# A change to a kernel

A Trainium2 kernel in Tile for eight cores. Each change is traced through the code before it is run; then its result is given, and at the end why.

## The inputs

From the reference program:

~~~python
D_MODEL = 1024
BATCH = 1
SEQ = 256
DEPTH = 2
CHUNK = 64
Q_BLOCK = 128
HEAD_DIM = 64
EPS = 1e-6
NEG_INF = -1e30
A_HEADS = 8
A_KV_HEADS = 2
A_GROUP = A_HEADS // A_KV_HEADS
A_WINDOW = 128
A_WIN_CHUNKS = A_WINDOW // CHUNK
B_HEADS = 8
IDX_HEADS = 8
IDX_DIM = 32
TOPK_MAX = 256
C_HEADS = 8
C_Q_LORA = 384
C_KV_LORA = 256
C_NOPE = 64
C_ROPE = 32
C_V = 64
ROPE_BASE = 10000.0
NUM_BUCKETS = 32
MAX_DISTANCE = 128
N_BRANCH = 3
BRANCH_W = A_HEADS * HEAD_DIM
XA_HEADS = 4
XA_HEAD_DIM = D_MODEL // XA_HEADS
N_MEM = 256
D_FF = 3584
N_EXPERTS = 8
TOP_K_EXPERTS = 2
IN_SPLITS = (A_HEADS * HEAD_DIM, A_KV_HEADS * HEAD_DIM, A_KV_HEADS * HEAD_DIM,
             B_HEADS * HEAD_DIM, HEAD_DIM, HEAD_DIM,
             IDX_HEADS * IDX_DIM, IDX_DIM, IDX_HEADS,
             C_Q_LORA, C_KV_LORA, C_ROPE,
             N_BRANCH * D_MODEL)
IN_COLS = sum(IN_SPLITS)
kernel_name = "chunk_causal_hybrid_gated_mixers_moe"
~~~

The reference program's inputs, by name, type and shape, before any split over the cores:

~~~text
x: bfloat16 [1, 256, 1024]
mem: bfloat16 [1, 256, 1024]
rel_bias: bfloat16 [32, 16]
norm_mix: bfloat16 [2, 1024]
w_in: bfloat16 [2, 1024, 5448]
sinks: bfloat16 [2, 8]
mla_q_norm: bfloat16 [2, 384]
mla_kv_norm: bfloat16 [2, 256]
mla_w_uq: bfloat16 [2, 384, 768]
mla_w_ukv: bfloat16 [2, 256, 1024]
w_branch: bfloat16 [2, 3, 512, 1024]
w_out: bfloat16 [2, 1024, 1024]
norm_xa: bfloat16 [2, 1024]
norm_mem: bfloat16 [2, 1024]
xa_wq: bfloat16 [2, 1024, 1024]
xa_wkv: bfloat16 [2, 1024, 2048]
xa_wo: bfloat16 [2, 1024, 1024]
norm_ffn: bfloat16 [2, 1024]
ffn_w_gu: bfloat16 [1, 1024, 7168]
ffn_w_down: bfloat16 [1, 3584, 1024]
moe_w_router: bfloat16 [1, 1024, 8]
moe_b_router: bfloat16 [1, 8]
moe_w_gu: bfloat16 [1, 8, 1024, 7168]
moe_w_down: bfloat16 [1, 8, 3584, 1024]
final_norm: bfloat16 [1024]
~~~

## The kernel

This version passes the check below. Parts that the changes do not touch are left out, as marked.

~~~python
import contextlib
import ml_dtypes
import numpy as np
import concourse.bass as bass
from concourse import mybir
AF = mybir.ActivationFunctionType
ALU = mybir.AluOpType
AX = mybir.AxisListType
BF = mybir.dt.bfloat16
F32 = mybir.dt.float32
FR = mybir.dt.float32r
GROUPS = [list(range(8))]
# ... lines 13 to 16 left out
D = 1024
S = 256
# ... lines 19 to 41 left out
def _consts():
# ... lines 43 to 67 left out
    mm = np.zeros((128, 9), np.float32)
# ... lines 69 to 77 left out
    hs = np.zeros((128, 256), np.float32)
# ... lines 79 to 83 left out
    pos = np.arange(128)
# ... lines 85 to 97 left out
def kernel(tc, ins, outs):
# ... lines 99 to 102 left out
    vpid = nc.vector.partition_id()
# ... lines 104 to 120 left out
    ):
        wp = stack.enter_context(tc.sbuf_pool(name="wts", bufs=1))
        kp = stack.enter_context(tc.sbuf_pool(name="work", bufs=1))
        ld = nc.sync.dma_start
        def mmt(shape, dt=F32, name="mm"):
            return pm.tile(shape, dt, name="mm", tag="mm")
        def tpt(shape, dt=BF):
            return pt.tile(shape, dt, name="tp", tag="tp")
        def sst(shape, dt=F32):
            return pt.tile(shape, dt, name="ss", tag="ss")
        mm = nc.tensor.matmul
        tr = nc.tensor.transpose
        V = nc.vector
        ACT = nc.scalar
        def allgather(dst, src, pat="R p f -> S p R f"):
            with tc.collective(replica_groups=GROUPS, shared_outs=[dst], sems=1) as cc:
                (recv,) = cc.sems
                inc = cc.remote_dma_broadcast_einops(dst, src, remote_sem=recv, repeat=pat)
                cc.wait_inc(recv, inc, acquire=[dst])
        def alltoall(dst, src, pat="R p S f -> S p R f"):
            with tc.collective(replica_groups=GROUPS, shared_outs=[dst], sems=1) as cc:
                (recv,) = cc.sems
                inc = cc.remote_dma_broadcast_einops(dst, src, remote_sem=recv, rearrange=pat)
                cc.wait_inc(recv, inc, acquire=[dst])
        ones = cp.tile([128, 128], BF, name="ones")
# ... lines 146 to 153 left out
        cbf = cp.tile([128, 128 + 128 + 224 + 64 + 128 + 128], BF, name="cbf")
        ACT.dma_start(out=cbf[:], in_=C["bf"][:, :])
        ident, jrev = cbf[:, 0:128], cbf[:, 128:256]
# ... lines 157 to 169 left out
        for s in QS:
            lo, hi = max(89 * s, 40), min(89 * s + 89, 424)
            pieces.append((s, s, lo - 89 * s + 32, hi - lo, "q", lo - 40))
        for s in KS:
            lo, hi = max(89 * s, 424), min(89 * s + 89, 680)
# ... lines 175 to 204 left out
        def load_win(l, part):
            src = ins["w_in"][l].rearrange("(k p) m -> p k m", p=128)
            st = 2 if l else 8
# ... lines 208 to 247 left out
        def prep_mla(l):
# ... lines 249 to 258 left out
            nc.gpsimd.tensor_mul(w2[:, :, 128:192], w2b[:, :, 64:128], gk.to_broadcast([128, 4, 64]))
            yield
        def load_merge(l):
            st = 2 if l else 8
            w = wp.tile([128, 8, 128], BF, name="wbac")
            ldk(w[0:64], ins["w_branch"][l, 1].rearrange("(r p) m -> p r m", p=64), st)
            ldk(w[64:128], ins["w_branch"][l, 2].rearrange("(r p) m -> p r m", p=64), st)
            wb = wp.tile([64, 8, 128], BF, name="wbb")
            ldk(wb[:], ins["w_branch"][l, 0].rearrange("(r p) m -> p r m", p=64), st)
# ... lines 268 to 276 left out
        def load_xo(l):
            wo = wp.tile([128, 8, 128], BF, name="wxo")
            ldk(wo[:], ins["xa_wo"][l].rearrange("(k p) m -> p k m", p=128), 2 if l else 8)
            W["xo"] = wo
        def load_gu():
            w = mp.tile([128, 8, 896], BF, name="wgu", tag="wmoe", bufs=2)
            src = ins["ffn_w_gu"][0].rearrange("(k p) m -> p k m", p=128)
            for k in range(8):
                ld(out=w[:, k, 0:448], in_=src[:, k, bass.ds(pid * 448, 448)])
                ld(out=w[:, k, 448:896], in_=src[:, k, bass.ds(pid * 448 + FF, 448)])
            W["gu"] = w
        def load_dn():
            wd = mp.tile([112, 8, 4, 128], BF, name="wdn", tag="wmd")
            for r in range(8):
                src = ins["ffn_w_down"][0, 448 * r : 448 * r + 448].rearrange("(p j) m -> p j m", j=4)
                for j in range(0, 4, 2):
                    ld(out=wd[:, r, j : j + 2], in_=src[:, j : j + 2])
# ... lines 294 to 296 left out
        def gate(ap):
            n = ngate[0]
            ngate[0] += 1
            ld(out=cells[0:1, n : n + 1], in_=ap)
# ... lines 301 to 305 left out
        pidone = cp.tile([128, 8], F32, name="pidone")
# ... lines 307 to 309 left out
        ld(out=cm[:], in_=C["mask"][:, :])
        ld(out=cf[:], in_=C["f"][:, :])
        ld(out=pmrow[:], in_=C["pm"][bass.ds(pid, 1), :])
        ld(out=pidone[:], in_=C["one"][bass.ds(pid, 1), :].partition_broadcast(128))
        ld(out=xmine[:], in_=ins["x"][0][:, bass.ds(pid * 128, 128)].rearrange("(t p) d -> p t d", p=128))
        ps = tpt([128, 128], F32)
        for i in range(30):
            if i == 20:
                mm(ps[:, 0:64], ones[:], ones[:, bass.ds(tpid, 64)], start=True, stop=True)
            mm(ps[:], ones[:], ones[:], start=True, stop=True)
        mm(ps[:], ones[:], ones[:], start=True, stop=True)
        gps = tpt([128, 16])
        tr(gps[:], gna[:], ident[0:16, 0:16])
# ... lines 323 to 329 left out
        def drain(g):
            for _ in g:
                pass
        def warm(n, w=512):
            ps = tpt([128, 512], F32)
            for _ in range(n):
                mm(ps[:, 0:w], ones[:], cbf[:, 0:w] if w > 128 else ones[:], start=True, stop=True)
# ... lines 337 to 342 left out
        def spread(cols, n, evict):
# ... lines 344 to 346 left out
            ps = sst([128, 128 * n])
            for t in range(n):
                for h in range(2):
                    mm(
                        ps[:, 128 * t : 128 * t + 128],
                        hl[:, h, t : t + 1].to_broadcast([128, 128]),
                        ident,
# ... lines 354 to 357 left out
        def spread_rb(rt):
            rb = kp.tile([128, S], F32, name="rb")
            spread(rt[:], 2, lambda ps: ACT.copy(rb[:], ps[:]))
            return rb
        def attend(qs, ks, vs, extra, dst, sink=False, fine=False, norm=None, late=None, alloc=sst):
            norm = norm or ACT.mul
# ... lines 364 to 366 left out
            for t in range(2):
                nk = 128 * (t + 1)
                ps[t] = alloc([128, nk])
                ex = extra(t)
                mm(ps[t][:], qs[:, 128 * t : 128 * t + 128], ks[:, 0:nk], start=True, stop=False)
                for i, (l_, r_) in enumerate(ex):
                    mm(ps[t][:], l_, r_, start=False, stop=(late is None and i == len(ex) - 1))
            yield
            if late:
                for t in range(2):
                    ex = late(t)
                    for i, (l_, r_) in enumerate(ex):
                        mm(ps[t][:], l_, r_, start=False, stop=(i == len(ex) - 1))
                yield
            es = {}
            for t in range(2):
                nm[t] = kp.tile([128, 1], F32, name="nm", bufs=4)
                V.tensor_reduce(nm[t][:], ps[t][:], axis=AX.X, op=ALU.max, negate=True)
# ... lines 385 to 390 left out
                ACT.activation(p[t][:, 0:nk], ps[t][:], AF.Exp, bias=nm[t][:], accum_out=sm[t][:])
                if sink:
                    es[t] = kp.tile([128, 1], F32, name="es", bufs=2)
                    ACT.activation(es[t][:], W["sink"][:], AF.Exp, bias=nm[t][:])
# ... lines 395 to 405 left out
            for t in range(2):
                nb = t + 1
                pT[t] = kp.tile([128, 2, 128], pdt, name="pT%d" % fine, bufs=2)
                if fine:
                    ptp = mmt([128, 2, 128])
                    pad(ptp[:].rearrange("p b f -> p (b f)"), 0 if t else 8)
                    for b in range(nb):
                        mm(ptp[:, b], p[t][:, 128 * b : 128 * b + 128], identr[:], start=True, stop=True)
                else:
                    ptp = tpt([128, 2, 128])
                    for b in range(nb):
                        tr(ptp[:, b], p[t][:, 128 * b : 128 * b + 128], ident)
# ... lines 418 to 420 left out
            for t in range(2):
                po = (mmt if fine else tpt)([64, 128], F32)
                for b in range(t + 1):
                    mm(po[:], vs(b), pT[t][:, b], start=(b == 0), stop=(b == t))
                ACT.copy(dst[:, 128 * t : 128 * t + 128], po[:])
                yield
        def update(pss, scale):
            V.scalar_tensor_tensor(xres[:], pss, scale, xres[:], op0=ALU.mult, op1=ALU.add)
# ... lines 429 to 431 left out
        def gather_x(g, lo=True, fill=None, nfill=100, nwarm=0):
            n = S if lo else S // 2
            pay = kp.tile([128, n + 2], F32, name="pay%d" % n)
            hi = pay[:, 0 : S // 2].bitcast(BF)
            sqp = kp.tile([128, S], BF, name="sqp")
            ACT.activation(sqp[:], xres[:], AF.Square)
            V.tensor_scalar_mul(hi, xres[:], gown[:, g : g + 1])
            if lo:
                V.scalar_tensor_tensor(
                    pay[:, S // 2 : S].bitcast(BF), xres[:], gown[:, g : g + 1], hi, op0=ALU.mult, op1=ALU.subtract
                )
            ps = tpt([128, 2], F32)
            for t in range(2):
                mm(ps[:, t : t + 1], sqp[:, 128 * t : 128 * t + 128], onesd[:, 0:1], start=True, stop=True)
            V.tensor_scalar_add(pay[:, n : n + 2], ps[:], EPS / 8)
            nx = cp.tile([128, 8, n + 2], F32, name="nx", tag="nx")
            allgather(nx[:], pay[:])
            drainfill(fill, nfill)
            if nwarm:
                warm(nwarm)
            rt = cp.tile([128, 2], F32, name="rt", bufs=3)
            V.reduce_sum(rt[:], nx[:, :, n : n + 2].rearrange("p r t -> p t r"), axis=AX.X)
            nc.gpsimd.tensor_tensor(rt[:], rt[:], mhalf[:, 0:2], op=ALU.pow)
            return nx[:, :, 0 : S // 2].bitcast(BF), nx[:, :, S // 2 : S].bitcast(BF) if lo else None, rt
# ... lines 456 to 467 left out
        xT, xL = nx[:, :, 0 : S // 2].bitcast(BF), nx[:, :, S // 2 : S].bitcast(BF)
        rt = cp.tile([128, 2], F32, name="rt", bufs=3)
        junk = kp.tile([128, D], BF, name="junk", tag="sq")
        def load_mem():
            mtok = mp.tile([128, 2, D], BF, name="mtok", tag="wmd")
            ld(out=mtok[:], in_=ins["mem"][0].rearrange("(t p) d -> p t d", p=128))
            W["mtok"] = mtok
        def load_wkv(l):
            wkv = mp.tile([128, 8, 512], BF, name="wkv", tag="wmd")
            src = ins["xa_wkv"][l].rearrange("(k p) m -> p k m", p=128)
            ldk(wkv[:, :, 0:256], src[:, :, bass.ds((pid // 2) * 256, 256)], 2 if l else 8)
            ldk(wkv[:, :, 256:512], src[:, :, bass.ds((pid // 2) * 256 + 1024, 256)], 2 if l else 8)
            W["wkv", l] = wkv
        def setup_bias():
            ps = sst([2, 512])
            mm(ps[:], tab[:], oh[:], start=True, stop=True)
            V.tensor_copy(grow[:], ps[:])
            ld(out=gdr[:], in_=grow[:])
        def setup_ba():
            for b in range(2):
                base = gdr[b : b + 1, 0:256]
                ap = bass.AP(tensor=base.tensor, offset=base.offset, ap=[[1, 128], [1, 256]])
                ld(out=toep[:, b], in_=ap)
            nc.gpsimd.tensor_add(ba[:, 0:128], toep[:, 0, 128:256], cm[:, 384:512])
            nc.gpsimd.tensor_add(ba[:, 128:384], toep[:, 0], cm[:, 512:768])
        ps_t1 = mmt([128, S])
        def t1(k):
            mm(ps_t1[:], W["in", 0, 0][:, k], xT[:, k], start=(k == 0), stop=False)
            mm(ps_t1[:], W["in", 0, 0][:, k], xL[:, k], start=False, stop=(k == 7))
        wr = cp.tile([128, 8, 8], BF, name="wr")
        br = cp.tile([128, 8], BF, name="br")
        iot = cp.tile([128, 256], F32, name="iot")
        tps = {}
        dmy = sst([128, 512])
        def pad(ps, n, w=256):
            for _ in range(n):
                mm(ps[:, 0:w], ones[:, 0 : ps.shape[0]], cbf[:, 0:w], start=True, stop=True)
        def xtr(k):
            tps[k] = ps = (mmt([128, 2, 128], BF) if k in (2, 3, 4) else (sst if k == 7 else tpt)([128, 2, 128], BF))
            for t in range(2):
                tr(ps[:, t], xtok[:, t, 128 * k : 128 * k + 128], ident)
        for k in range(5):
            xtr(k)
        pad(dmy, 3)
        V.tensor_copy(tab[:].unsqueeze(2), tab16[:].rearrange("p (t h) -> p t h", t=2)[:, :, bass.ds(vpid, 1)])
        for k in range(8):
            psf = tps[k][:].rearrange("p t f -> p (t f)")
            if k in (0, 4):
                ACT.activation(junk[:], xtok[:, k // 4], AF.Square, accum_out=rt[:, k // 4 : k // 4 + 1])
            if k in (0, 1, 4):
                V.tensor_scalar_mul(xT[:, k], psf, gmix[:, k : k + 1])
            else:
                ACT.mul(xT[:, k], psf, gmix[:, k : k + 1])
            V.scalar_tensor_tensor(xL[:, k], psf, gmix[:, k : k + 1], xT[:, k], op0=ALU.mult, op1=ALU.subtract)
            if k == 5:
                V.tensor_scalar(rt[:], rt[:], 1.0 / 1024, EPS, op0=ALU.mult, op1=ALU.add)
                nc.gpsimd.tensor_tensor(rt[:], rt[:], mhalf[:, 0:2], op=ALU.pow)
            if k < 3:
                xtr(k + 5)
            if k >= 2:
                t1(k - 2)
                pad(dmy, 2)
# ... lines 530 to 534 left out
        pad(dmy, 2)
        t1(7)
        pad(dmy, 6)
        def setup_late():
            V.tensor_copy(omask[:], mmask)
            V.tensor_copy(sel2[:], selb_)
            V.tensor_copy(identr[:], ident)
# ... lines 542 to 546 left out
            ps = tpt([128, 2, 128])
            for t in range(2):
                tr(ps[:, t], xmine[:, t], ident)
            V.tensor_copy(xres[:], ps[:].rearrange("p t f -> p (t f)"))
            yield
            gps = tpt([128, 128])
            tr(gps[:], gn[:], ident)
            V.tensor_copy(gcol[:], gps[:])
            V.tensor_copy(
                gown[:].unsqueeze(2), gcol[:, 0:64].rearrange("p (j k) -> p j k", k=8)[:, :, bass.ds(vpid, 1)]
# ... lines 557 to 559 left out
        def mem_prep():
# ... lines 561 to 563 left out
            junk = kp.tile([128, D], BF, name="junk", tag="sq")
# ... lines 565 to 569 left out
            for k in range(8):
                ps = tpt([128, 2, 128])
                for t in range(2):
                    tr(ps[:, t], mtok[:, t, 128 * k : 128 * k + 128], ident)
                ACT.copy(memT[:, k], ps[:].rearrange("p t f -> p (t f)"))
                yield
            V.tensor_scalar(mrt[:], mrt[:], 1.0 / 1024, EPS, op0=ALU.mult, op1=ALU.add)
# ... lines 577 to 579 left out
            spread(mrt[:], 2, lambda ps: ACT.copy(mrb[:], ps[:]))
            W["mrb"] = mrb
            yield
        def mem_hi(l):
            W["hl", l] = hl = mp.tile([128, 2, 8, S], BF, name="memhl", tag="wmoe", bufs=2)
            for k in range(8):
                ACT.mul(hl[:, 0, k], W["memT"][:, k], gcol[:, 32 + 8 * l + k : 33 + 8 * l + k])
                yield
        def mem_lo(l):
            hl = W["hl", l]
            for k in range(8):
                g = gcol[:, 32 + 8 * l + k : 33 + 8 * l + k]
                V.scalar_tensor_tensor(
                    hl[:, 1, k], W["memT"][:, k], g, hl[:, 0, k], op0=ALU.mult, op1=ALU.subtract
                )
                yield
        def mem_kv(l):
# ... lines 597 to 609 left out
            def vmm(b):
                ps = mmt([128, S])
                for k in range(8):
                    mm(ps[:], hl[:, 0, k, 128 * b : 128 * b + 128], wkv[:, k, 256:512], start=(k == 0), stop=(k == 7))
                ACT.mul(vm[:, b], ps[:], mrt[:, b : b + 1])
            if l == 1:
                for b in range(2):
                    ps = mmt([128, S])
# ... lines 618 to 624 left out
            k0 = mmt([128, S])
# ... lines 626 to 632 left out
            k1 = mmt([128, S])
# ... lines 634 to 640 left out
        GU, DN = {}, {}
        def moe_gu(c, pool=None, paced=False):
            gsrc = ins["moe_w_gu"][0, 0].rearrange("(k p) (g f) -> p k g f", p=128, g=2)
            wg = (pool or mp).tile([128, 8, 2, 512], BF, name="wmoe", tag="wmoe", bufs=2)
            for g in range(2):
                if paced:
                    for k in range(8):
                        for h in range(0, 512, 256):
                            f = 512 * c + h
                            ld(out=wg[:, k, g, h : h + 256], in_=gsrc[:, k, g, f : f + 256])
                            yield
                else:
                    for k in range(0, 8, 4):
                        ld(out=wg[:, k : k + 4, g], in_=gsrc[:, k : k + 4, g, 512 * c : 512 * c + 512])
            GU[c] = wg
        def moe_dn(j0, n, tag="wmd", pool=None, bufs=3, paced=False):
            if tag == "wmd":
                wd = (pool or mp).tile([128, 4, D], BF, name="wmd", tag=tag, bufs=bufs)
            else:
                wd = wnp.tile([128, 3, D], BF, name=tag, tag=tag)
            st = 512 if paced else D
            for j in range(n):
                r0 = 128 * (j0 + j)
                for h in range(0, D, st):
                    ld(out=wd[:, j, h : h + st], in_=ins["moe_w_down"][0, 0, r0 : r0 + 128, h : h + st])
                    yield
                DN[j0 + j] = wd[:, j]
# ... lines 668 to 673 left out
        def project(l):
            win1 = W["in", l, 1]
            W["qT"], W["kT"] = qT, kT = kp.tile([128, S], BF, name="qT"), kp.tile([128, S], BF, name="kT")
            for dst, c0, sc in ((qT, 0, 0.125), (kT, 128, 1.0)):
                ps = mmt([128, S])
                for k in range(8):
                    mm(ps[:], win1[:, k, c0 : c0 + 128], xT[:, k], start=(k == 0), stop=(k == 7))
                V.scalar_tensor_tensor(dst[:], ps[:], sc, rb[:], op0=ALU.mult, op1=ALU.mult)
                yield
            W["vab"] = vab = kp.tile([128, 2, 128], BF, name="vab")
            for t in range(2):
                ps = mmt([128, 128])
                for k in range(8):
                    mm(ps[:], xT[:, k, 128 * t : 128 * t + 128], win1[:, k, 256:384], start=(k == 0), stop=(k == 7))
                ACT.mul(vab[:, t], ps[:], rt[:, t : t + 1])
# ... lines 689 to 702 left out
        def gates(l):
            win2 = W["in", l, 2]
            W["gt"] = gt = kp.tile([128, 3, S], F32, name="gz")
            for j in range(3):
                ps = (mmt if l and j == 0 else sst)([128, S])
                for k in range(8):
                    mm(ps[:], win2[:, k, 128 * j : 128 * j + 128], xT[:, k], start=(k == 0), stop=(k == 7))
                    if k == 3:
                        yield
                ACT.copy(gt[:, j], ps[:])
# ... lines 713 to 716 left out
        def index(SH):
            iwT = kp.tile([8, 32], F32, name="iwT")
            iq = kp.tile([64, 8, 32], F32, name="iq")
            V.tensor_copy(iq[32:64], SH[0:32, :, bass.ds(vpid * 32, 32)])
            V.tensor_copy(iwT[:], SH[64:72, 0, bass.ds(vpid * 32, 32)])
            pl = [mmt([128, S]), mmt([128, S])]
            pad(pl[0][:], 0 if W["l"] else 12)
# ... lines 724 to 731 left out
            pw = tpt([128, 2, 32], F32)
# ... lines 733 to 739 left out
            V.tensor_mul(e4w[:], pw[:], e4.unsqueeze(1).to_broadcast([128, 2, 32]))
            yield
            ps = mmt([32, S])
            pad(ps[:], 0 if W["l"] else 3)
            mm(ps[:], ones[0:1, 0:32], pmrow[:], start=True, stop=False)
# ... lines 745 to 749 left out
            for i in range(8):
                m8 = kp.tile([32, 8], F32, name="m8", bufs=2)
                V.max(m8[:], cur[:])
                V.match_replace(sc[i % 2][:], m8[:], cur[:], GONE)
# ... lines 754 to 756 left out
            V.tensor_scalar(dm[:], cur[:], -2e38, NEG, op0=ALU.is_gt, op1=ALU.mult)
        qcs = float((384.0 / 96.0) ** 0.5)
        def mla(SH):
# ... lines 760 to 764 left out
            ps = tpt([128, 4], F32)
# ... lines 766 to 776 left out
            pq = mmt([128, S])
            for i, k in enumerate(QS):
                mm(pq[:], w1[:, k], SR[:, k], start=(i == 0), stop=(i == 4))
            pk = mmt([128, S])
            for i, k in enumerate(KS):
                mm(pk[:], w2[:, i, 0:128], SR[:, k], start=(i == 0), stop=(i == 3))
            pv = mmt([128, 2, 64])
# ... lines 784 to 794 left out
            def evict(ps):
                ACT.mul(Mk[0:64], ps[0:64, 256:512], 16.0)
                hold.append(ps)
            spread(rr[:], 4, evict)
            rr16 = kp.tile([128, 2], F32, name="rr16")
            ACT.mul(rr16[:], rr[:, 2:4], 16.0)
            vC = kp.tile([128, 2, 64], FR, name="vC")
            for t in range(2):
                ACT.mul(vC[:, t], pv[:, t], rr16[:, t : t + 1])
# ... lines 804 to 806 left out
            V.scalar_tensor_tensor(csq[:], hold[0][:, 0:256], qcs, CS, op0=ALU.mult, op1=ALU.mult)
            yield
            pk = mmt([128, S])
            mm(pk[:], sel2[:], kt[:], start=True, stop=True)
            kC = kp.tile([128, S], FR, name="kC")
            ACT.copy(kC[:], pk[:])
# ... lines 813 to 815 left out
            yield from attend(
# ... lines 817 to 819 left out
                lambda t: [(ident, cm[:, 0:128] if t == 0 else cm[:, 128:384])],
# ... lines 821 to 824 left out
        for l in range(2):
# ... lines 826 to 831 left out
            else:
                ps = mmt([128, S])
                for k in range(8):
                    mm(ps[:], win0[:, k], xT[:, k], start=(k == 0), stop=False)
            rb = spread_rb(rt)
            if l:
                for k in range(8):
                    mm(ps[:], win0[:, k], xL[:, k], start=False, stop=(k == 7))
# ... lines 840 to 842 left out
            allgather(SH[:], sh[:])
# ... lines 844 to 855 left out
            else:
                drain(project(1))
                mhi = prep = memp = iter(())
            W["l"] = l
            def warmer():
                while True:
                    warm(8, 256)
# ... lines 863 to 881 left out
            drain(idx)
            drain(fa)
            DM = kp.tile([32, 8, S], BF, name="DM")
            OBC = kp.tile([128, 8, S], BF, name="OBC")
            OA = kp.tile([64, 8, S], BF, name="OA", tag="tokbig")
            shared = tc.collective(replica_groups=GROUPS, shared_outs=[DM[:], OA[:], OBC[:]], sems=3)
            cc = shared.__enter__()
            def send(i, dst, src):
                inc = cc.remote_dma_broadcast_einops(dst, src, remote_sem=cc.sems[i], repeat="R p f -> S p R f")
                cc.wait_inc(cc.sems[i], inc, acquire=[dst])
# ... lines 892 to 901 left out
            batt = attend(
# ... lines 903 to 911 left out
                alloc=mmt,
# ... lines 913 to 918 left out
            drain(fill)
            drain(batt)
            send(2, OBC[:], obc[:])
            shared.__exit__(None, None, None)
# ... lines 923 to 931 left out
            drain(fg)
            drain(mhi)
            gt = W["gt"]
            mg = kp.tile([128, S], F32, name="mg")
            pa, pb, pc = mmt([128, S]), mmt([128, S]), mmt([128, S])
            pad(pa[:], 10 if l else 0)
            for r in range(8):
                mm(pa[:], W["ba"][:, r], OA[:, r], start=(r == 0), stop=(r == 7))
            V.scalar_tensor_tensor(mg[:], gt[:, 0], 1.0, pa[:], op0=ALU.add, op1=ALU.mult)
# ... lines 941 to 945 left out
            V.scalar_tensor_tensor(mt_[:], gt[:, 2], 1.0, pc[:], op0=ALU.add, op1=ALU.mult)
            V.tensor_add(mg[:], mg[:], mt_[:])
            mt_ = kp.tile([128, S], F32, name="mt_", bufs=2)
            V.scalar_tensor_tensor(mt_[:], gt[:, 1], 1.0, pb[:], op0=ALU.add, op1=ALU.mult)
# ... lines 950 to 952 left out
            allgather(MG[:], mgb[:])
            memgen = mem_kv(0) if l == 0 else kv1
            if l == 0:
                take(memgen, 2)
                drain(mlo)
            else:
                take(memgen, 2)
            ps = mmt([128, S])
# ... lines 961 to 963 left out
            xT, xL, rt = gather_x(2 + l, fill=memgen, nwarm=6 * l)
            km, vm = KV[l]
            qx = kp.tile([128, 2, 128], FR, name="qx", tag="csq")
            pq = [mmt([128, 128]), mmt([128, 128])]
            for h, xx in enumerate((xT, xL)):
                for b in range(2):
                    for k in range(8):
                        mm(
                            pq[b][:],
                            W["q"][:, k, 128 * b : 128 * b + 128],
                            xx[:, k, bass.ds((tpid & 1) * 128, 128)],
# ... lines 975 to 977 left out
                if h == 0:
                    rb = spread_rb(rt)
            for b in range(2):
                V.scalar_tensor_tensor(
                    qx[:, b], pq[b][:], 0.0625, rb[:, bass.ds((vpid & 1) * 128, 128)], op0=ALU.mult, op1=ALU.mult
                )
            ps = sst([128, S])
# ... lines 985 to 987 left out
            V.tensor_reduce(nm[:], ps[:], axis=AX.X, op=ALU.max, negate=True)
            p = kp.tile([128, 256], F32, name="prob", bufs=4)
            sm = kp.tile([128, 1], F32, name="sm", bufs=4)
            ACT.activation(p[:], ps[:], AF.Exp, bias=nm[:], accum_out=sm[:])
            rs = kp.tile([128, 1], F32, name="rs", bufs=4)
            V.reciprocal(rs[:], sm[:])
            pb = kp.tile([128, 256], BF, name="pb0", bufs=2)
            V.tensor_scalar_mul(pb[:], p[:], rs[:])
            ptp = tpt([128, 2, 128])
            for b in range(2):
                tr(ptp[:, b], pb[:, 128 * b : 128 * b + 128], ident)
            pT = kp.tile([128, 2, 128], BF, name="pT0", bufs=2)
            V.tensor_copy(pT[:], ptp[:])
            ox = kp.tile([128, 2, 128], BF, name="ox")
            po = mmt([128, 2, 128])
            for db in range(2):
                for b in range(2):
                    mm(po[:, db], vm[:, b, 128 * db : 128 * db + 128], pT[:, b], start=(b == 0), stop=(b == 1))
            ACT.copy(ox[:], po[:])
            OX = kp.tile([128, 8, 2, 128], BF, name="OX", tag="OBC")
            allgather(OX[:], ox[:], "R p d f -> S p R d f")
            if l == 0:
                load_merge(1)
                load_out(1)
                load_xq(1)
# ... lines 1013 to 1026 stand in the diff
                mix(moe_dn(3, 3, "win2", paced=True))
                load_mla_norms(1)
                prep = prep_mla(1)
                hid = kp.tile([112, 2, 2, S], BF, name="hid", tag="rl")
                H0 = mp.tile([112, 8, 2, S], BF, name="HID0", tag="wmoe", bufs=2)
                H1 = kp.tile([112, 8, 2, S], BF, name="HID1", tag="SH")
                HIDs = [H0, H1]
                shared = tc.collective(replica_groups=GROUPS, shared_outs=[H0[:], H1[:]], sems=2)
                cc = shared.__enter__()
                wgu = W["gu"][:].rearrange("p k (g f j) -> p k g f j", g=2, j=4)
                for j in range(4):
                    pg = mmt([112, S])
                    pu = mmt([112, S])
                    for k in range(8):
                        mm(pg[:], wgu[:, k, 0, :, j], xT[:, k], start=(k == 0), stop=(k == 7))
                    if j == 0:
                        rb = spread_rb(rt)
                    for k in range(8):
                        mm(pu[:], wgu[:, k, 1, :, j], xT[:, k], start=(k == 0), stop=(k == 7))
                    gs = kp.tile([112, S], F32, name="gs", tag="prob", bufs=4)
# ... lines 1047 to 1051 left out
                    V.scalar_tensor_tensor(gs[:], th[:], 1.0, gs[:], op0=ALU.add, op1=ALU.mult)
                    V.tensor_mul(hid[:, j // 2, j % 2], gs[:], us[:])
                    if j == 0:
                        gps = tpt([128, 128])
                        tr(gps[:], gn[:], ident)
                        V.tensor_copy(gcol[:], gps[:])
                    take(prep)
                    if j % 2:
                        inc = cc.remote_dma_broadcast_einops(
                            HIDs[j // 2][:], hid[:, j // 2], remote_sem=cc.sems[j // 2], repeat="R p j f -> S p R j f"
                        )
                        cc.wait_inc(cc.sems[j // 2], inc, acquire=[HIDs[j // 2][:]])
                shared.__exit__(None, None, None)
                drain(mem_hi(1))
                drain(mem_lo(1))
                kv1 = mem_kv(1)
                ps = mmt([128, S])
                for hh in range(2):
                    if hh:
                        warm(6)
                    for r in range(8):
                        for j in range(2):
                            mm(
                                ps[:],
                                W["dn"][:, r, 2 * hh + j],
                                HIDs[hh][:, r, j],
                                start=(hh + r + j == 0),
                                stop=(hh == 1 and r == 7 and j == 1),
                            )
                update(ps[:], 0.5)
                xT, xL, rt = gather_x(1, fill=kv1, nfill=1, nwarm=5)
                mix(moe_gu(0, paced=True), chain(moe_dn(6, 4, paced=True), moe_dn(10, 4, paced=True)))
                mix(moe_dn(14, 3, "win1", paced=True))
                mix(moe_dn(17, 3, "win2", paced=True))
                mix(moe_gu(1, paced=True), moe_dn(20, 4, paced=True))
        stack.close()
        kp = stack.enter_context(tc.sbuf_pool(name="moework", bufs=1, reuse_waits="tile"))
        XR = kp.tile([128, 8, 32], F32, name="XR")
        alltoall(XR[:], xres[:].rearrange("p (s f) -> p s f", s=8))
        gate(xT[0:1, 0, 0:2].bitcast(F32))
# ... lines 1092 to 1098 stand in the diff
                for k in range(8):
                    mm(
                        ps[:, t],
                        xx[:, k, 128 * t : 128 * t + 128],
                        wr[:, k],
                        start=(h + k == 0),
# ... lines 1105 to 1164 stand in the diff
                    iot[:, 128 * b : 128 * b + 128],
                    pos[:, t : t + 1],
                    sel[:, t : t + 1],
                    op0=ALU.is_equal,
# ... lines 1169 to 1180 stand in the diff
                            ps[:, k],
                            hx[:, t, 512 * h + 128 * k : 512 * h + 128 * k + 128],
                            dsp[:, t],
# ... lines 1184 to 1227 stand in the diff
                    for k in range(0, 8, 4):
                        ld(out=GU[c % 4][:, k : k + 4, g], in_=gsrc[:, k : k + 4, g, 512 * c : 512 * c + 512])
            for c in range(4 if again else 0):
                refill(c)
            for c in range(7):
                wg = GU[c % 4]
                pg = mmt([128, 4, n])
                pu = mmt([128, 4, n])
                for dst, g in ((pg, 0), (pu, 1)):
                    for j in range(4):
                        for k in range(8):
                            mm(
                                dst[:, j],
                                wg[:, k, g, 128 * j : 128 * j + 128],
                                hs[:, k, 0:n],
                                start=(k == 0),
                                stop=(k == 7),
                            )
                th = kp.tile([128, 4, 128], F32, name="mth", bufs=2)
                tv = th[:, :, 0:n]
                ACT.activation(tv, pg[:], AF.Tanh, scale=0.5)
                V.scalar_tensor_tensor(tv, tv, 1.0, pg[:], op0=ALU.add, op1=ALU.mult)
# ... lines 1250 to 1300 stand in the diff
        V.tensor_add(xs[:], ps[:].rearrange("p (k f) -> p k f", k=8), XR[:])
        sq = kp.tile([128, 8, 32], BF, name="fsq")
# ... lines 1303 to 1321 stand in the diff
~~~

## The check

Each version is built for the chip and then run in the instruction-level simulator with its race detector on. The run must end, and the outputs must be finite and agree with the reference within bounds. A version can fail by a data race, a semaphore race, a deadlock, NaN or inf, wrong values, a read of memory that it has not written, or a refusal by the build. The simulator fills memory that was never written with NaN and refuses most reads of bytes that still belong to an earlier tile. Tile gives a tile its slot at its first write; tiles of one tag take their slots in the order in which the code first writes them, while other ready work may be reordered; a deadlock over slots is found when the kernel is built. The race detector takes semaphore waits and drains, with what follows from them, as order. Queue order serves between TensorE's matmuls and transposes, except in the row-tile case below; on another engine it does not order a compute instruction's write after an earlier compute instruction's read, whatever the distance. It also counts as data races, when nothing orders them, two engines on one PSUM bank and 32-partition quadrant, reads included; two matmuls from different row tiles of one tiling mode into one bank and quadrant; and two Pool instructions in which different Q7 cores both read or both write the same 16 partitions, the cores being counted from each operand's start partition. A wait on an engine's compute instruction covers its earlier compute instructions. Most reads of SBUF or PSUM bytes last written under another tensor's name are refused, padding included.

## Change 1, to the kernel above

~~~diff
--- before.py
+++ after.py
@@ -1013,14 +1013,14 @@
                 ld(out=wr[:], in_=ins["moe_w_router"][0].rearrange("(k p) m -> p k m", p=128))
                 ld(out=br[:], in_=ins["moe_b_router"][0:1, :].partition_broadcast(128))
                 ld(out=iot[:], in_=C["it"][:, :])
-            warm(13)
+            warm(8)
             ps = mmt([128, 2, 128])
             for h in range(4):
                 for db in range(2):
                     i = 2 * h + db
                     mm(ps[:], W["xo"][:, i], OX[:, 2 * h : 2 * h + 2, db], start=(i == 0), stop=(i == 7))
             update(ps[:].rearrange("p a b -> p (a b)"), 1.0)
-            xT, xL, rt = gather_x(6 + l, lo=(l == 1), nwarm=7)
+            xT, xL, rt = gather_x(6 + l, lo=(l == 1), nwarm=7 + 7 * l)
             if l == 0:
                 load_xo(1)
                 mix(moe_dn(0, 3, "win1", paced=True))
@@ -1092,7 +1092,6 @@
         drain(moe_gu(2, kp))
         drain(moe_gu(3, kp))
         drain(moe_dn(24, 4, pool=kp, bufs=1))
-        hd = kp.tile([128, 28, 128], BF, name="hd")
         ps = sst([128, 2, 8])
         for t in range(2):
             for h, xx in enumerate((xT, xL)):
@@ -1105,60 +1104,52 @@
                         stop=(h == 1 and k == 7),
                     )
         lg = kp.tile([128, 2, 8], F32, name="lg")
-        V.tensor_mul(lg[:], ps[:], rt[:].unsqueeze(2).to_broadcast([128, 2, 8]))
-        V.tensor_add(lg[:], lg[:], br[:].unsqueeze(1).to_broadcast([128, 2, 8]))
+        sel = kp.tile([128, 2], F32, name="sel")
+        selb = kp.tile([128, 2], BF, name="selb")
+        hx = kp.tile([128, 2, D], BF, name="hx")
+        for i in range(4):
+            t, h = i // 2, i % 2
+            psx = (mmt if t else tpt)([128, 4, 128], BF)
+            for k in range(4):
+                tr(psx[:, k], xT[:, 4 * h + k, 128 * t : 128 * t + 128], ident)
+            ACT.mul(hx[:, t, 512 * h : 512 * h + 512], psx[:].rearrange("p k f -> p (k f)"), rt[:, t : t + 1])
         m8 = kp.tile([128, 2, 8], F32, name="mx8")
         for t in range(2):
+            V.scalar_tensor_tensor(lg[:, t], ps[:, t], rt[:, t : t + 1], br[:], op0=ALU.mult, op1=ALU.add)
+        for t in range(2):
             V.max(m8[:, t], lg[:, t])
-        ls = kp.tile([128, 2, 8], F32, name="ls")
-        V.tensor_sub(ls[:], lg[:], m8[:, :, 0:1].to_broadcast([128, 2, 8]))
-        ex = kp.tile([128, 2, 8], F32, name="ex")
-        ACT.activation(ex[:], ls[:], AF.Exp)
-        hx = kp.tile([128, 2, D], BF, name="hx")
-        for t in range(2):
-            for h in range(2):
-                psx = (mmt if t else tpt)([128, 4, 128], BF)
-                for k in range(4):
-                    tr(psx[:, k], xT[:, 4 * h + k, 128 * t : 128 * t + 128], ident)
-                ACT.copy(hx[:, t, 512 * h : 512 * h + 512], psx[:].rearrange("p k f -> p (k f)"))
-        rhl = kp.tile([128, 2, 2], BF, name="rhl")
-        msk = kp.tile([128, 2, 8], F32, name="msk")
-        V.tensor_tensor(msk[:], lg[:], m8[:, :, 1:2].to_broadcast([128, 2, 8]), op=ALU.is_ge)
-        one8 = pidone[:].unsqueeze(1).to_broadcast([128, 2, 8])
-        selm = kp.tile([128, 2, 8], F32, name="selm")
-        V.tensor_mul(selm[:], msk[:], one8)
-        sel = kp.tile([128, 2], F32, name="sel")
-        V.reduce_sum(sel[:], selm[:], axis=AX.X)
-        selb = kp.tile([128, 2], BF, name="selb")
-        V.tensor_copy(selb[:], sel[:])
+        mine = lg[:, :, bass.ds(vpid, 1)]
+        V.tensor_tensor(selb[:].unsqueeze(2), mine, m8[:, :, 1:2], op=ALU.is_ge)
+        V.tensor_tensor(sel[:].unsqueeze(2), mine, m8[:, :, 1:2], op=ALU.is_ge)
         pp = sst([128, 4])
+        pad(pp, 4, 4)
+        mm(pp[:, 2:3], ones[:], selb[:, 0:1], start=True, stop=False)
+        mm(pp[:, 2:3], ones[:], selb[:, 1:2], start=False, stop=True)
         mm(pp[:, 0:1], upper, selb[:, 0:1], start=True, stop=True)
         mm(pp[:, 1:2], upper, selb[:, 1:2], start=True, stop=False)
         mm(pp[:, 1:2], ones[:], selb[:, 0:1], start=False, stop=True)
-        mm(pp[:, 2:3], ones[:], selb[:, 0:1], start=True, stop=False)
-        mm(pp[:, 2:3], ones[:], selb[:, 1:2], start=False, stop=True)
         pos = kp.tile([128, 3], F32, name="pos")
         V.tensor_copy(pos[:], pp[:, 0:3])
         cnt = kp.tile([1, 1], mybir.dt.int32, name="cnt")
-        def counts():
-            V.tensor_copy(cnt[:, 0:1], pos[0:1, 2:3])
         ghl = kp.tile([128, 2, 2], BF, name="ghl")
         def gate_weights():
-            exm = kp.tile([128, 2, 8], F32, name="exm")
-            V.tensor_mul(exm[:], ex[:], msk[:])
+            ls = kp.tile([128, 2, 8], F32, name="ls")
+            V.tensor_sub(ls[:], lg[:], m8[:, :, 0:1].to_broadcast([128, 2, 8]))
+            ex = kp.tile([128, 2, 8], F32, name="ex")
+            ACT.activation(ex[:], ls[:], AF.Exp)
+            msk = kp.tile([128, 2, 8], F32, name="msk")
+            V.tensor_tensor(msk[:], lg[:], m8[:, :, 1:2].to_broadcast([128, 2, 8]), op=ALU.is_ge)
+            V.tensor_mul(msk[:], msk[:], ex[:])
             den = kp.tile([128, 2], F32, name="den")
-            V.reduce_sum(den[:], exm[:], axis=AX.X)
-            V.tensor_mul(exm[:], ex[:], selm[:])
-            num = kp.tile([128, 2], F32, name="num")
-            V.reduce_sum(num[:], exm[:], axis=AX.X)
+            V.reduce_sum(den[:], msk[:], axis=AX.X)
             V.reciprocal(den[:], den[:])
             gw = kp.tile([128, 2], F32, name="gw")
-            V.scalar_tensor_tensor(gw[:], num[:], 0.5, den[:], op0=ALU.mult, op1=ALU.mult)
+            V.tensor_mul(gw[:].unsqueeze(2), msk[:, :, bass.ds(vpid, 1)], den[:].unsqueeze(2))
+            V.tensor_scalar_mul(gw[:], gw[:], 0.5)
             V.tensor_copy(ghl[:, :, 0], gw[:])
             V.tensor_sub(ghl[:, :, 1], gw[:], ghl[:, :, 0])
         part = kp.tile([128, 8, 8, 32], BF, name="part")
-        def dispatch(b):
-            dsp = kp.tile([128, 2, 128], BF, name="dsp")
+        def dispatch(b, hs, dsp, dT):
             for t in range(2):
                 V.tensor_scalar(
                     dsp[:, t],
@@ -1169,12 +1160,11 @@
                     op1=ALU.mult,
                 )
             if b == 0:
-                counts()
-                V.tensor_copy(rhl[:, 0], rt[:])
-                V.tensor_sub(rhl[:, 1], rt[:], rhl[:, 0])
-            hps = []
+                V.tensor_copy(cnt[:, 0:1], pos[0:1, 2:3])
             for h in range(2):
                 ps = mmt([128, 4, 128])
+                if b == 0 and h == 0:
+                    pad(ps[:].rearrange("p a b -> p (a b)"), 3)
                 for k in range(4):
                     for t in range(2):
                         mm(
@@ -1184,44 +1174,41 @@
                             start=(t == 0),
                             stop=(t == 1),
                         )
-                hps.append(ps)
-                if h == 0:
-                    ps = sst([128, 128])
-                    for i in range(4):
-                        mm(
-                            ps[:],
-                            rhl[:, i // 2, i % 2 : i % 2 + 1].to_broadcast([128, 128]),
-                            dsp[:, i % 2],
-                            start=(i == 0),
-                            stop=(i == 3),
-                        )
-                    rsl = kp.tile([128, 128], F32, name="rsl")
-                    ACT.copy(rsl[:], ps[:])
-            hs = kp.tile([128, 8, 128], BF, name="hs")
-            for h in range(2):
-                V.tensor_mul(hs[:, 4 * h : 4 * h + 4], hps[h][:], rsl[:].unsqueeze(1).to_broadcast([128, 4, 128]))
+                V.tensor_copy(hs[:, 4 * h : 4 * h + 2], ps[:, 0:2])
+                ACT.copy(hs[:, 4 * h + 2 : 4 * h + 4], ps[:, 2:4])
             if b == 0:
                 gate_weights()
-            dT = kp.tile([128, 2, 128], BF, name="dT")
-            ps = tpt([128, 2, 128])
+            ps = (mmt if b else tpt)([128, 2, 128], BF)
             for t in range(2):
                 tr(ps[:, t], dsp[:, t], ident)
             ACT.copy(dT[:], ps[:])
-            return hs, dT, dsp
-        def slot_gates(dsp):
-            pg_ = tpt([128, 2], F32)
+        def slot_gates(dsp, gsl):
+            pg_ = mmt([128, 2])
             for t in range(2):
                 mm(pg_[:], dsp[:, t], ghl[:, t], start=(t == 0), stop=(t == 1))
-            gsl = kp.tile([128, 1], F32, name="gsl")
             V.reduce_sum(gsl[:], pg_[:], axis=AX.X)
-            return gsl
-        def experts(n, hs, y, again):
+        def experts(n, hs, y, yt, again):
             def down(c):
-                if again:
-                    drain(moe_dn(4 * c, 4))
+                first = 0 if again else 24
                 for i in range(4 * c, 4 * c + 4):
                     for h in range(2):
-                        mm(y[h][:], hd[:, i], DN[i][:, 512 * h : 512 * h + 512], start=(i == 0), stop=(i == 27))
+                        mm(
+                            y[h][:],
+                            hd[:, i],
+                            DN[i][:, 512 * h : 512 * h + 512],
+                            start=(i == first),
+                            stop=(again and i == 27),
+                        )
+            def down_t(c):
+                for k in range(8):
+                    for i in range(4 * c, 4 * c + 4):
+                        mm(
+                            yt[k // 4][:, k % 4, 0:n],
+                            DN[i][:, 128 * k : 128 * k + 128],
+                            hd[:, i, 0:n],
+                            start=False,
+                            stop=(i == 23 and k % 4 == 3),
+                        )
             def refill(c):
                 gsrc = ins["moe_w_gu"][0, 0].rearrange("(k p) (g f) -> p k g f", p=128, g=2)
                 for g in range(2):
@@ -1250,51 +1237,80 @@
                 V.tensor_mul(hd[:, 4 * c : 4 * c + 4, 0:n], tv, pu[:])
                 if c < 3:
                     refill(c + 4)
+                if c == 2 and not again:
+                    slot_gates(dsp, gsl)
                 if c:
-                    down(c - 1)
+                    (down if again else down_t)(c - 1)
+            if not again:
+                V.tensor_copy(yts[:, 0:4, 0:n], yt[0][:, :, 0:n])
+                ACT.copy(yts[:, 4:8, 0:n], yt[1][:, :, 0:n])
             down(6)
-        def combine(b, y, dsp, dT):
-            gsl = slot_gates(dsp)
-            ysb = kp.tile([128, D], BF, name="ysb")
-            V.tensor_scalar_mul(ysb[:, 0:512], y[0][:], gsl[:])
-            ACT.mul(ysb[:, 512:1024], y[1][:], gsl[:])
-            for k in range(8):
-                ps = mmt([128, S])
-                mm(
-                    ps[:],
-                    ysb[:, 128 * k : 128 * k + 128],
-                    dT[:].rearrange("p t f -> p (t f)"),
-                    start=True,
-                    stop=True,
-                )
-                psr = ps[:].rearrange("p (s f) -> p s f", s=8)
-                if b:
-                    V.tensor_add(part[:, :, k], part[:, :, k], psr)
-                elif k % 2:
-                    ACT.copy(part[:, :, k], psr)
-                else:
-                    V.tensor_copy(part[:, :, k], psr)
+            if not again:
+                for k in range(8):
+                    mm(
+                        y[k // 4][:, 128 * (k % 4) : 128 * (k % 4) + 128],
+                        yts[:, k],
+                        ident,
+                        start=False,
+                        stop=(k % 4 == 3),
+                    )
         hd = kp.tile([128, 28, 128], BF, name="hd")
-        hs, dT, dsp = dispatch(0)
-        V.memset(hd[:, :, 96:128], 0.0)
+        hs = kp.tile([128, 8, 128], BF, name="hs")
+        dsp = kp.tile([128, 2, 128], BF, name="dsp")
+        dT = kp.tile([128, 2, 2, 128], BF, name="dT")
+        ysb = kp.tile([128, 2, D], BF, name="ysb")
+        yts = kp.tile([128, 8, 128], BF, name="yts")
+        gsl = kp.tile([128, 1], F32, name="gsl")
+        nc.gpsimd.memset(dT[:, 1], 0.0)
+        nc.gpsimd.memset(ysb[:, 1], 0.0)
+        nc.gpsimd.memset(hd[:, 24:28, 96:128], 0.0)
+        nc.gpsimd.memset(yts[:, :, 96:128], 0.0)
+        zero = kp.tile([128, 128], BF, name="zero")
+        nc.gpsimd.memset(zero[:], 0.0)
+        dispatch(0, hs, dsp, dT[:, 0])
         y = [sst([128, 512]), sst([128, 512])]
+        yt = [tpt([128, 4, 128], F32), tpt([128, 4, 128], F32)]
+        for b in range(2):
+            mm(yt[b][:].rearrange("p a b -> p (a b)"), zero[:], cbf[:, 0:512], start=True, stop=False)
         n = nc.values_load(cnt[0:1, 0:1], min_val=0, max_val=256)
         with tc.If(n > 96, preferred_fallthrough_block=False) as many:
             with tc.If(n > 112, preferred_fallthrough_block=False) as most:
-                experts(128, hs, y, False)
+                experts(128, hs, y, yt, False)
+                with tc.If(n > 128, preferred_fallthrough_block=False):
+                    dsp1 = kp.tile([128, 2, 128], BF, name="dsp1")
+                    gsl1 = kp.tile([128, 1], F32, name="gsl1")
+                    dispatch(1, hs, dsp1, dT[:, 1])
+                    y1 = [mmt([128, 512]), mmt([128, 512])]
+                    experts(128, hs, y1, None, True)
+                    slot_gates(dsp1, gsl1)
+                    for h in range(2):
+                        V.tensor_scalar_mul(ysb[:, 1, 512 * h : 512 * h + 512], y1[h][:], gsl1[:])
             with most.Else():
-                experts(112, hs, y, False)
+                experts(112, hs, y, yt, False)
         with many.Else():
-            experts(96, hs, y, False)
-        combine(0, y, dsp, dT)
-        with tc.If(n > 128, preferred_fallthrough_block=False):
-            hs, dT, dsp = dispatch(1)
-            y = [sst([128, 512]), sst([128, 512])]
-            experts(128, hs, y, True)
-            combine(1, y, dsp, dT)
+            experts(96, hs, y, yt, False)
+        for h in range(2):
+            V.tensor_scalar_mul(ysb[:, 0, 512 * h : 512 * h + 256], y[h][:, 0:256], gsl[:])
+            ACT.mul(ysb[:, 0, 512 * h + 256 : 512 * h + 512], y[h][:, 256:512], gsl[:])
+        for k in (0, 2, 1, 3, 4, 6, 5, 7):
+            ps = mmt([128, S])
+            for b in range(2):
+                mm(
+                    ps[:],
+                    ysb[:, b, 128 * k : 128 * k + 128],
+                    dT[:, b].rearrange("p t f -> p (t f)"),
+                    start=(b == 0),
+                    stop=(b == 1),
+                )
+            psr = ps[:].rearrange("p (s f) -> p s f", s=8)
+            if k % 4 >= 2:
+                ACT.copy(part[:, :, k], psr)
+            else:
+                V.tensor_copy(part[:, :, k], psr)
         RM = kp.tile([128, 8, S], BF, name="RM")
         alltoall(RM[:], part[:].rearrange("p s k f -> p s (k f)"))
         ps = mmt([128, S])
+        pad(ps[:], 12)
         for r in range(8):
             mm(ps[:], ident, RM[:, r], start=(r == 0), stop=(r == 7))
         xs = kp.tile([128, 8, 32], F32, name="xs")
@@ -1303,19 +1319,30 @@
         ACT.activation(sq[:], xs[:], AF.Square)
         xg = kp.tile([128, 8, 32], BF, name="xg")
         V.tensor_mul(xg[:], xs[:], gcol[:, 96:104].unsqueeze(2).to_broadcast([128, 8, 32]))
-        st = tpt([32, 1], F32)
+        st = sst([32, 1])
         for k in range(8):
             mm(st[:], sq[:, k], onesd[:, 0:1], start=(k == 0), stop=(k == 7))
         fs = kp.tile([32, 1], F32, name="fs")
         V.tensor_scalar_add(fs[:], st[:], EPS)
         nc.gpsimd.tensor_tensor(fs[:], fs[:], mhalf[0:32, 0:1], op=ALU.pow)
-        pso = tpt([32, 8, 128])
+        pso = [tpt([32, 4, 128]), tpt([32, 4, 128])]
         for k in range(8):
-            tr(pso[:, k], xg[:, k], ident)
-        xo = kp.tile([32, D], BF, name="xo")
-        psf = pso[:].rearrange("p k f -> p (k f)")
-        V.tensor_scalar_mul(xo[:, 0:512], psf[:, 0:512], fs[:])
-        ACT.mul(xo[:, 512:1024], psf[:, 512:1024], fs[:])
-        XO = mp.tile([32, 8, D], BF, name="XO", tag="wmoe", bufs=2)
-        allgather(XO[:], xo[:])
-        ld(out=out[0].rearrange("(r p) d -> p r d", p=32), in_=XO[:])
+            tr(pso[k // 4][:, k % 4], xg[:, k], ident)
+        xo = kp.tile([32, 2, 512], BF, name="xo")
+        X0 = mp.tile([32, 8, 512], BF, name="XO0", tag="wmoe", bufs=2)
+        X1 = mp.tile([32, 8, 512], BF, name="XO1", tag="wmoe", bufs=2)
+        XO = [X0, X1]
+        shared = tc.collective(replica_groups=GROUPS, shared_outs=[X0[:], X1[:]], sems=2)
+        cc = shared.__enter__()
+        for h in range(2):
+            psf = pso[h][:].rearrange("p k f -> p (k f)")
+            V.tensor_scalar_mul(xo[:, h, 0:256], psf[:, 0:256], fs[:])
+            ACT.mul(xo[:, h, 256:512], psf[:, 256:512], fs[:])
+            inc = cc.remote_dma_broadcast_einops(XO[h][:], xo[:, h], remote_sem=cc.sems[h], repeat="R p f -> S p R f")
+            cc.wait_inc(cc.sems[h], inc, acquire=[XO[h][:]])
+        shared.__exit__(None, None, None)
+        for h in range(2):
+            ld(
+                out=out[0].rearrange("(r p) d -> p r d", p=32)[:, :, 512 * h : 512 * h + 512],
+                in_=XO[h][:],
+            )
~~~

### Trace

1. Hunks in order.
 - `warm(8)` and `nwarm=7 + 7 * l` change filler matmuls on tag `tp`.
 - The early unused `hd` goes.
 - Router: `lg` by `scalar_tensor_tensor`, `hx` scaled by `rt`, `selb`/`sel` from a `bass.ds(vpid, 1)` column, `pp` reordered after `pad(pp, 4, 4)`, `gate_weights` rewritten.
 - `dispatch` takes its buffers, drops the `rsl` path and splits evictions between V and ACT.
 - `experts` gains `down_t` into `yt` (tag `tp`), `yts`, and identity matmuls into `y`; `again` no longer reloads `DN`.
 - The second pass moves inside the `n > 112` branch; the combine accumulates over `b`.
 - Output: two `pso`, `X0`/`X1` in tag `wmoe`, one collective with two semaphores.

2. Router operands. `V.scalar_tensor_tensor(lg[:, t], ps[:, t], rt[:, t : t + 1], br[:], ...)` has one PSUM input, one SBUF tensor and one pointer scalar, all from partition 0. The Trainium skill's PSUM page allows VectorE at most one tensor input from PSUM, so this is legal. `mine` is [128,2,1], as are `m8[:, :, 1:2]` and `selb[:].unsqueeze(2)`. The register `vpid` belongs to the vector engine and every use is on V. The old mask was the row `C["one"][bass.ds(pid, 1)]`; choosing column `vpid` equals it if that row is one-hot at `pid`. Its filling line is left out, but the name and the use `selm = msk * one8` fit.

3. Does scaling `hx` early fit the layout? `tr(psx[:, k], xT[..., 128 * t ...])` puts tokens on partitions, and `rt[:, t : t + 1]` is that token's factor. The one-hot `dsp` then selects scaled rows, so removing `rsl` and `rhl` loses nothing.

4. `pp` flags. `pad` writes columns 0:4 with start. Column 2 starts, then adds with `start=False`, and its group finishes. Only then do columns 0 and 1 start; a start clears bits and leaves data. Column 1 accumulates directly after its own start. No group is open across another's start, so `pos` gets the right three columns.

5. `gate_weights`. `msk` becomes is_ge times `ex`; `den` sums it; `gw` takes this core's column times 1/den, then 0.5. An unselected token gets 0. This equals the old num·0.5/den. `ghl` is written in both halves before `slot_gates` reads it.

6. `dispatch` evictions: `V.tensor_copy(hs[:, 4 * h : 4 * h + 2], ps[:, 0:2])` beside `ACT.copy(..., ps[:, 2:4])` share a bank. Could they collide? Nothing in the source orders them by hand, but Tile serializes two engines on a bank within one tensor. The same holds for the halves of `y[h]` and `pso[h]`.

7. PSUM accumulation in the first pass. `yt[b]` gets `zero.T @ cbf[:, 0:512]` with start: all 512 columns become 0 with their bits set, on all quadrants. `cbf` is 800 columns wide. At c=1 `down_t(0)` adds i=0..3; at c=6 `down_t(5)` adds i=20..23. All use `start=False`, so no clear interferes between the four k-regions. The last matmul of each bank is k=3 or k=7 with i=23, which carries stop. Then `yts` is copied and `down(6)` starts `y[h]` at i=24 over all 512 columns. The eight identity matmuls add `yts[:, k].T` to [slots, 128] blocks, and the last per bank stops. The 28 blocks are each counted once.

8. Uncovered columns. With n=96, `yts[:, :, 0:96]` is written by the copies and 96:128 by the Pool memset. `hd[:, 24:28, 96:128]` is likewise zeroed; for i<24 only `0:n` is read. With n=112, 96:112 is overwritten and 112:128 remains 0. With n=128 all is written. So `y` is finite for every slot, and `gsl` is zero for unused slots because `dsp` columns there are zero. The Pool writes precede V's writes under a Tile-made dependency, and all memsets start at partition 0, so cores keep their own partitions.

9. Is `DN` intact in the second pass? The removed reload was `drain(moe_dn(4 * c, 4))`. All 28 entries are loaded before the If, and the old first pass read all 28 directly, so they coexisted. Nothing now writes those tiles between. `GU` is overwritten by `refill(c + 4)`, and `again` refills 0..3 first. Then `y1` starts at i=0 and stops at 27.

10. PSUM slots. The pool lines are left out. `y` needs two `ss`, and `yt` two `tp`. The prologue's `tps` 0 and 1 are both first written before either is read, so `tp` has two slots. `dispatch(0)` finishes its `tp` use before `yt`. Until `yts` is copied, no printed line takes `tp`; `dispatch(1)` uses mmt for its transpose, and `slot_gates` uses mmt. In the second pass the `mm` order is pg0, pu0, pg1, pu1, y1[0], y1[1], pg2, pu2. With four slots, `y1` takes those freed by c=0 and the later pairs rotate over the other two. With three, pu2 would never find one. Two `tp`, two `ss` and four `mm` make eight banks; that four is not printed, though the prologue's layout fits it. `st` by sst comes after `y` is read, and `pso` after `yt`.

11. Control flow and combine. The inner `If(n > 128)` lies within the `most` block, so `most.Else()` still follows its own If. When it is skipped, `ysb[:, 1]` and `dT[:, 1]` hold Pool zeros, so b=1 adds 0. First writes of `y` inside branches existed before; `gsl` now does the same, and all three branches write it at c=2. The k order covers 0..7 once, so `part` is complete.

12. Output. `X0` and `X1` are [32,8,512] BF, 8 KiB per partition, inside the 16 KiB `wmoe` slots, and their first access follows the last `GU` use. The send of `xo[:, h]` with "R p f -> S p R f" fills the tile; each wait uses its own `cc.sems[h]`, so no wait can be met by the other's increments. V and ACT write `xo[:, 1]` while send 0 reads `xo[:, 0]`: disjoint bytes. Each final `ld` moves [32,8,512] into matching columns.

13. Space. `dT` adds 512 bytes, `ysb` 2048, `yts` 2048, `zero` 256, `dsp1` 512; `rsl` frees 512. About 4.8 KiB grows in this pool; the space total over all pools cannot be formed here.

14. Weighing. No fault is established. The riskiest access is the `start=False` accumulation into `yt` and then `y`; it is closed by `mm(yt[b]..., zero[:], cbf[:, 0:512], start=True, stop=False)` and by `start=(i == first)` with first 24. Remaining doubt lies in the unseen `mm` slot count and the space total. The forecast is that the version passes.

Verdict before the run: it passes the check (chance of passing: 80 in 100).

### Result

The version passed the check.

## Why change 1 passed

A near version deadlocked:

~~~text
concourse.bass_interp.DeadlockException: Deadlock detected!
Tile wmd_3347 (needed by I-3150, BassTileConditionalBlock from kernel.py::1280) is waiting for a slot of tag 'wmd' (without tag= or offset=, a tile's tag is its name) of pool 'moew' (bufs=3); all of that tag's slots are held by wmd_1492, wmd_1509, wmd_1557.
If the tiles on a line above must be live at the same time, raise bufs= for their tag or give some of them another tag.
Core 0 deadlocked waiting for tile slot wmd_3347 (space=SB, bytes=1048576, tag=Some("wmd_moew_104")) in instruction I-3150
~~~

From that version to this one:

~~~diff
--- before.py
+++ after.py
@@ -1190,6 +1190,4 @@
         def experts(n, hs, y, yt, again):
             def down(c):
-                if again:
-                    drain(moe_dn(4 * c, 4))
                 first = 0 if again else 24
                 for i in range(4 * c, 4 * c + 4):
@@ -1210,5 +1208,5 @@
                             hd[:, i, 0:n],
                             start=False,
-                            stop=(i == 23),
+                            stop=(i == 23 and k % 4 == 3),
                         )
             def refill(c):
@@ -1251,6 +1249,6 @@
                 for k in range(8):
                     mm(
-                        y[k // 4][0:n, 128 * (k % 4) : 128 * (k % 4) + 128],
-                        yts[:, k, 0:n],
+                        y[k // 4][:, 128 * (k % 4) : 128 * (k % 4) + 128],
+                        yts[:, k],
                         ident,
                         start=False,
@@ -1267,4 +1265,5 @@
         nc.gpsimd.memset(ysb[:, 1], 0.0)
         nc.gpsimd.memset(hd[:, 24:28, 96:128], 0.0)
+        nc.gpsimd.memset(yts[:, :, 96:128], 0.0)
         zero = kp.tile([128, 128], BF, name="zero")
         nc.gpsimd.memset(zero[:], 0.0)
~~~

It holds because the second pass rereads the `DN` tiles already in SBUF. The most breakable place is the move of that pass into the arm `If(n > 112)`, which also holds the first pass. `down` there, with `again` true, only runs matmuls; it asks for no new tile.

The near version kept `drain(moe_dn(4 * c, 4))`. Each call takes a new tile of tag `wmd`. Its message says that `wmd_3347`, needed by `I-3150`, a `BassTileConditionalBlock`, waits while `wmd_1492`, `wmd_1509`, `wmd_1557` hold all three slots. Those are likely the tiles of `moe_dn(6, 4)`, `moe_dn(10, 4)` and `moe_dn(20, 4)`, which the first pass in the same arm reads.

The rule: a conditional's contents are scheduled as one unit, and a slot frees only after its tile's last accessor. By the diff's line numbers, line 1280 of the near version is the inner `If(n > 128)`. It needed a slot held by tiles written before the conditional and read in the enclosing arm, which free only when that conditional ends. The scheduling rule is Tile's; the held slots are the message's.

The same reload stood in the kernel before the change, but in a separate `If(n > 128)` after `combine(0, y, dsp, dT)`. The first conditional had ended there, so its tiles could be released. `refill` needs no slot: it writes into existing `GU` tiles. The deadlock was found at build, so no program existed.

On a chip. No chip run of this version is shown, and a pass in the simulator leaves that open.

The trace in hindsight. Step 9 decided it in part: 3+3+4+4+3+3+4+4 makes the 28 entries, and they stay intact without the reload. It asked only whether the data survive, not why a reload in that arm could not get a slot.

One sentence of step 10 is false: "With three, pu2 would never find one." The last reader of `pg` is the `V.scalar_tensor_tensor` that stands before `V.tensor_mul(hd[:, 4 * c : 4 * c + 4, 0:n], tv, pu[:])`, so the slot of pg2 frees without pu2, and pu2 can take it. Step 10's "so `tp` has two slots" does not follow from the prologue, since one slot could be read and reused there; its four `mm` slots are a guess from left-out lines, as it says. Step 2's one-hot mask also rests on a left-out line.

Step 13's growth, over the tiles that it lists, recounts to 4,864 bytes. The pass settles its space doubt, and that `yt` and `y1` find slots.

To carry over. When a pass that loads fresh tiles is moved into a conditional arm, check whether the tiles that already hold that tag's slots when the block begins are read in the same block; if all of them are, none of those slots can free before the block ends. Tiles first written inside the block are another matter: the old `If(n > 128)` passed seven reloads through the three slots.
